# A change to a kernel

A Trainium2 kernel in Tile. Each change is traced through the code before it is run; then its result is given, and at the end why.

## The inputs

From the reference program:

~~~python
D_MODEL = 1024
BATCH = 1
SEQ = 1024
DEPTH = 1
DEC_BATCH = 8
DEC_SEQ = 16
PAST_LEN = 256
CHUNK = 64
D_MIX = D_MODEL
SSD_WIDTH = D_MIX // 2
SSD_HEAD_DIM = 64
SSD_HEADS = SSD_WIDTH // SSD_HEAD_DIM
SSD_GROUPS = 2
SSD_HPG = SSD_HEADS // SSD_GROUPS
D_STATE = 128
CONV_W = 4
CONV_DIM = SSD_WIDTH + 2 * SSD_GROUPS * D_STATE
SSD_CHUNK = CHUNK
CMLP_WIDTH = D_MIX - SSD_WIDTH
CMLP_GROUPS = 4
CMLP_GDIM = CMLP_WIDTH // CMLP_GROUPS
CMLP_CHUNK = 128
D_FF = 4 * D_MODEL
N_MOD = 6
IN_DIM = SSD_WIDTH + CONV_DIM + SSD_HEADS + 2 * CMLP_WIDTH
RMS_EPS = 1e-6
LN_EPS = 1e-5
kernel_name = 'hybrid_ssd_chunkmlp_stream_step'
_first_inputs = setup_inputs
_narrow_inputs = setup_inputs
~~~

The reference program's inputs, by name, type and shape:

~~~text
x_prompt: float32 [1, 1024, 1024]
x_sample: float32 [8, 16, 1024]
state_conv: float32 [1, 8, 3, 1024]
state_ssd: float32 [1, 8, 8, 64, 128]
c_prompt: float32 [1, 1024]
c_sample: float32 [8, 1024]
w_mod: float32 [1, 1024, 6144]
b_mod: float32 [1, 6144]
norm_g: float32 [1, 4, 1024]
w_in: float32 [1, 1024, 2568]
conv_w: float32 [1, 4, 1024]
conv_b: float32 [1, 1024]
dt_bias: float32 [1, 8]
a_log: float32 [1, 8]
d_skip: float32 [1, 8]
ssd_norm_g: float32 [1, 512]
v_ln_g: float32 [1, 512]
v_ln_b: float32 [1, 512]
w_s: float32 [1, 4, 128, 128]
b_s: float32 [1, 4, 128]
w_out: float32 [1, 1024, 1024]
w_ff1: float32 [1, 1024, 4096]
w_ff2: float32 [1, 4096, 1024]
~~~

## The kernel

This version passes the check below. Parts that the changes do not touch are left out, as marked.

~~~python
from collections import deque
import numpy as np
import concourse.bass as bass
import concourse.tile as tile
from concourse import mybir
from concourse._compat import with_exitstack
from contextlib import ExitStack
F32 = mybir.dt.float32
F32R = mybir.dt.float32r
BF16 = mybir.dt.bfloat16
AF = mybir.ActivationFunctionType
ALU = mybir.AluOpType
PSUM = bass.MemoryType.PSUM
DRAM = bass.MemoryType.DRAM
P = 128
D = 1024
KD = 8
NT = 9
GT = 3
GW = 384
# ... lines 21 to 27 stand in the diff
HT_SLOTS = {0: (0, 1), 1: (2, 3), 2: (1, 2)}
GA_SLOT = {0: 4, 1: 1, 2: 7}
YA_SLOT = {0: 8, 1: 4, 2: 3}
# ... lines 31 to 37 stand in the diff
    same = (k // 16) == (i // 16)
    c = np.zeros((P, C_N), np.float32)
    c[:, C_ID:C_ID + P] = k == i
    c[:, C_UP:C_UP + P] = k <= i
    c[:, C_US:C_US + P] = (k <= i) & same
    c[:, C_BLK:C_BLK + P] = -1.0 * same
    c[:, C_IND:C_IND + 8] = (k // 16) == np.arange(8)[None, :]
    c[:, C_SEL:C_SEL + 9] = (k % 32) == np.arange(9)[None, :]
# ... lines 46 to 49 left out
WAIT = dict(
# ... lines 51 to 59 left out
    prep2_stat=9600, prep2_stat0=0, prep2_stat1=4400, prep2_stat2=1200, rr=11700, rr0=800, rr1=13000, rr2=400,
# ... lines 61 to 64 left out
ENG = dict(p1hi=0, p2hi=0, ychi=0, yc=1, xdt=1, xw=1, xnD=1, L0=0, L1=0, sp=0, vg=0, vb=1, xr=1, S=0, rr=0, sz=1)
LO_POOL = {0, 1, 6, 7, 8, 9, 10, 11, 12, 13, 14, 15, 16, 17, 18, 19, 20, 21, 22, 24, 25, 26, 27, 28, 31, 32, 33, 35, 36, 39, 40, 41, 42, 43, 44, 46, 52, 53, 54, 55, 56, 60, 63, 64, 66, 68, 70, 72, 73, 77, 79, 80, 83, 85, 87, 89, 90, 91, 92, 93, 94, 95, 96, 97, 98, 100, 102, 103}
HI_FLIP = {2, 3, 4, 7, 10, 11, 12, 15, 16, 18, 19, 20, 21, 22, 25, 29, 33, 34, 35, 36, 38, 43, 45, 46, 54, 55, 56, 57, 59, 60, 62, 63, 67, 68, 70, 73, 75, 76, 77, 78, 80, 81, 82, 83, 84, 85, 87, 93, 94, 96, 99, 102, 103}
# ... lines 68 to 74 left out
class Task:
    def __init__(self, gen):
        self.gen = gen
        self.done = False
        self.ready = 0.0
    def step(self, now):
        if not self.done and now >= self.ready:
            try:
                self.ready = now + (next(self.gen) or 0.0)
            except StopIteration:
                self.done = True
class Lane:
    def __init__(self):
        self.q = deque()
    def add(self, gen):
        t = Task(gen)
        self.q.append(t)
        return t
    def step(self, now):
        while self.q and self.q[0].done:
# ... lines 95 to 98 left out
def tile_block(ctx, tc, io, out):
    nc = tc.nc
    pe, act, dve, pool, sync = nc.tensor, nc.scalar, nc.vector, nc.gpsimd, nc.sync
    load = sync.dma_start
    x_prompt, x_sample, x_t, c_t, vecs, w_s_t, cache_t = [
        io[n] for n in ("x_prompt", "x_sample", "x_t", "c_t", "vecs", "w_s_t", "cache_t")]
    w_mod, w_mod_a, w_xbc, w_u, w_a0, w_a, w_o, w_f1, w_ff2 = [
# ... lines 106 to 117 left out
    const = ctx.enter_context(tc.tile_pool(name="const", bufs=1))
    sp = ctx.enter_context(tc.tile_pool(name="sp", bufs=1))
    wp = ctx.enter_context(tc.tile_pool(name="wp", bufs=3))
    ps = ctx.enter_context(tc.tile_pool(name="ps", bufs=4, space=PSUM))
    dr = ctx.enter_context(tc.tile_pool(name="dr", bufs=1, space=DRAM))
    ta = ctx.enter_context(tc.tile_pool(name="ta", bufs=1))
    mix_stack = ExitStack()
    tp = mix_stack.enter_context(tc.tile_pool(name="tp", bufs=1))
    ctx.enter_context(tc.manual_schedule())
    def mmt(name):
        return ps.tile([P, 512], F32, tag="mm", name=name)
    def auxt(name):
        return ps.tile([P, 512], F32, tag="aux", name=name)
    def slot(s, shape, dtype, name):
        return sp.tile(shape, dtype, tag=f"S{s}", name=name)
    def fslot(s, shape, dtype, name):
        return sp.tile(shape, dtype, tag=f"F{s}", name=name)
    def tb(name):
        return ta.tile([P, 512], F32, tag="tb", name=name)
    def xt(name):
        return ta.tile([P, D], F32, tag="x", name=name, bufs=2)
    def gt(name):
        return ta.tile([P, 256], F32, tag="g", name=name, bufs=3)
    def sm1(name):
        return const.tile([P, 1], F32, tag="sm", name=name, bufs=20)
    laneA, laneB, laneC, laneD, laneE = [Lane() for _ in range(5)]
# ... lines 144 to 151 left out
    def run(main):
        for ns in main:
            tick(ns)
    def finish(*tasks):
        for t in tasks:
            while not t.done:
                tick(500.0)
    xs0 = [xt("x0"), xt("x1"), slot(0, [P, D], F32, "x2")]
    craw = fslot(1, [P, KD, 9], F32, "craw")
    cs = const.tile([P, C_N], F32, name="cs")
    colv = const.tile([P, 88], F32, name="colv")
    load(out=xs0[0], in_=xin(0))
    load(out=craw, in_=c_t)
    load(out=cs, in_=cst)
    for t in (1, 2):
        load(out=xs0[t], in_=xin(t))
# ... lines 168 to 171 left out
    nones = const.tile([P, P], F32, name="nones")
    pool.memset(nones, -1.0)
    mhalf = const.tile([P, 1], F32, name="mhalf")
    pool.memset(mhalf, -0.5)
    cT = const.tile([P, KD, 32], F32, name="cT")
    pool.memset(cT, 0.0)
    halo = const.tile([P, 8, 3], F32, name="halo")
    pool.memset(halo, 0.0)
    sil = fslot(2, [P, KD, 9], F32, "sil")
# ... lines 181 to 183 left out
    cwh = const.tile([P, 40], F32, name="cwh")
    b1 = const.tile([P, 8], F32, name="b1")
# ... lines 186 to 188 left out
    def split(hi, lo, src, on_act=False):
        if on_act:
            act.copy(hi, src)
        else:
            dve.tensor_copy(hi, src)
        dve.tensor_tensor(lo, src, hi.bitcast(F32), op=ALU.subtract)
# ... lines 195 to 199 left out
    def transpose4(src, name):
        pt = auxt(name)
        for k in range(4):
            pe.transpose(pt[:, P * k:P * k + P], src[:, P * k:P * k + P], ident)
        return pt
    def transpose_split(src, dst, off, name):
        v = transpose4(src, name).rearrange("p (k i) -> p k i", k=4)
        hi = dst[:, :, 0, off:off + P]
        act.copy(hi, v)
        dve.tensor_tensor(dst[:, :, 1, off:off + P], v, hi.bitcast(F32), op=ALU.subtract)
    def seq_xbc(c0=0):
        return [(w_xbc[c], 8, P) for c in range(c0, 8)]
    def seq_rest():
        return ([(w_a0[h], 4, 264) for h in range(2)] + [(w_a[0, h], 4, 256) for h in range(2)]
                + [(w_u[c], 8, P) for c in range(4)] + [(w_a[i, h], 4, 256) for i in (1, 2) for h in range(2)])
    def seq_out():
        return [(w_o[c, kp], 2, 512) for c in range(2) for kp in range(4)]
    wseq = seq_xbc(5) + seq_rest()
    for g in (1, 2):
# ... lines 219 to 233 stand in the diff
        if i < 15:
            return ("x", 5 + i) if i < 3 else ("r", i - 3)
        j = (i - 15) % 28
        if i >= 71:
            return ("o", i - 71)
        return ("x", j) if j < 8 else ("r", j - 8) if j < 20 else ("o", j - 20)
    keep_at = {}
    for i in range(n_mix):
        if i >= 7:
# ... lines 243 to 260 stand in the diff
            if i < len(wseq) - 1:
                hi, lo = [wp.tile([P, a, b], F32R, tag=n, name=f"w{n[0]}{i}") for n in ("hi", "lo")]
            else:
                hi, lo = [ta.tile([P, a, b], F32R, tag="x", name=f"w{n}x", bufs=2) for n in "hl"]
            raw = raws.pop(i)
            his[i] = (hi, lo)
            state["ns"] += 1
            if is_kept(i):
# ... lines 269 to 275 stand in the diff
            lows[i] = (lo, raw, hi)
            if i >= n_mix:
                w_low()
    def w_low(upto=10 ** 9):
# ... lines 280 to 286 stand in the diff
            d = dr.tile(list(t.shape), F32, name=f"kl{i}")
            load(out=d, in_=t.bitcast(F32))
            kept[key_of(i)] = d
    def w_next(ahead=2, lahead=3):
        i = state["nu"]
        state["nu"] += 1
        w_low()
        w_store()
        w_split(i + ahead)
        w_load(i + lahead)
        if keep_at.get(key_of(i)) == i:
            stores.append((i, his[i][1]))
        return his.pop(i)
    T_B = 3 * 163.0
    T_A = 3 * 110.0
    modT = {}
    for n in ("sh1", "G1", "sh2", "G2"):
        modT[n] = const.tile([P, KD, 9], F32, name=f"mod_{n}")
    gd = [dr.tile([9, D], F32, name=f"gd{i}") for i in range(2)]
# ... lines 306 to 308 left out
    def gate_for(i, t, gs):
        if t < 8:
            return gate[i]
        for s in range(8):
            load(out=gs[16 * s:16 * s + 16, :], in_=gd[i][1 + s].partition_broadcast(16))
        return gs
    def mod_task(rd, i, subs, scratch, pace):
        name, cj, c0, p0, col0, ng = (("sh2", 2, 72, 0, 2048, 1), ("G2", 0, 80, 64, 5120, 3))[i]
        rows, bb = scratch[:, 0:512], scratch[:, 512:1024]
        nk = len(subs) // 2
        def ld(k):
            for jj in range(2):
                load(out=subs[2 * (k % nk) + jj], in_=w_mod[P * k:P * k + P, 2048 * rd + D * jj:2048 * rd + D * jj + D])
        for k in range(nk):
            ld(k)
        for j in range(2):
            r = slice(p0 + 32 * j, p0 + 32 * j + 32)
            load(out=bb[r, :], in_=b_mod[col0 + 512 * j:col0 + 512 * j + 512].partition_broadcast(32))
        yield wait("mod_load", i)
        for k in range(KD):
            pm = auxt(f"pm{rd}{k}")
            for j in range(4):
                pe.matmul(pm[32 * j:32 * j + 32, :], cT[:, k, :],
                          subs[2 * (k % nk) + j // 2][:, 512 * (j % 2):512 * (j % 2) + 512],
                          start=True, stop=True, skip_group_check=True)
            if k + nk < KD:
# ... lines 335 to 341 left out
        for j in range(2):
            r = slice(p0 + 32 * j, p0 + 32 * j + 32)
            load(out=gg[r, :], in_=norm_g[ng, 512 * j:512 * j + 512].partition_broadcast(32))
# ... lines 345 to 347 left out
        if name == "G2":
# ... lines 349 to 351 left out
        q = slice(p0, p0 + 64)
# ... lines 353 to 355 left out
        for j in range(2):
            load(out=gd[i][:, 512 * j:512 * j + 512], in_=bb[p0 + 32 * j:p0 + 32 * j + 9, :])
    def gate_load(i):
        gate[i] = const.tile([P, D], F32, tag="gate", name=f"gate{i}")
        load(out=gate[i], in_=gd[i][0].partition_broadcast(P))
    def prep_stat(x, t, which):
        ss = sm1(f"ss{which}{t}")
        act.activation(tb(f"junk{which}{t}").bitcast(BF16), x, AF.Square, accum_out=ss)
        return rstd(ss, D, 1e-6, f"r{which}{t}")
    def modulate(h, src, t, which, half):
        G, sh = modT[f"G{which}"], modT[f"sh{which}"]
        if t < 8:
            for k in range(4):
                kk = 4 * half + k
                act.activation(h[:, k, :], src[:, k, :], AF.Identity, scale=G[:, kk, 0:1], bias=sh[:, kk, 0:1])
        else:
            v = src.rearrange("p k (s i) -> p k s i", s=8)
            h4 = h.rearrange("p k (s i) -> p k s i", s=8)
            gb = G[:, 4 * half:4 * half + 4, 1:9].unsqueeze(3).to_broadcast([P, 4, 8, 16])
            sb = sh[:, 4 * half:4 * half + 4, 1:9].unsqueeze(3).to_broadcast([P, 4, 8, 16])
            dve.tensor_tensor(h4, v, gb, op=ALU.mult)
            dve.tensor_tensor(h4, h4, sb, op=ALU.add)
    def prep_half(x, t, dst, off, half):
        pt = transpose4(x[:, 512 * half:512 * half + 512], f"pt2{t}{half}")
# ... lines 380 to 386 stand in the diff
        while GT * g not in x1ok:
            yield
        r = prep_stat(xs[0], GT * g, 2)
        yield wait("prep2_stat", g)
        dve.tensor_scalar_mul(xs[0], xs[0], r)
        yield wait("prep2_norm", g)
        for tl in range(GT):
            t = GT * g + tl
            yield from prep_half(xs[tl], t, dst, P * tl, 0)
            if tl + 1 < GT:
                while t + 1 not in x1ok:
                    yield
                r = prep_stat(xs[tl + 1], t + 1, 2)
            yield wait("prep2_next", g)
            yield from prep_half(xs[tl], t, dst, P * tl, 1)
            if tl + 1 < GT:
                dve.tensor_scalar_mul(xs[tl + 1], xs[tl + 1], r)
            if tl == 0:
                xs[2] = get(2)
            yield wait("prep2_next", g)
    hT, gA, up, sz, dtx, yT = {}, {}, {}, {}, {}, {}
    def new_hT(g):
        hT[g] = [slot(s, [P, 4, 2, GW], F32R, f"hT{g}{i}") for i, s in enumerate(HT_SLOTS[g])]
    def new_gA(g):
        gA[g] = slot(GA_SLOT[g], [P, 8, GW], F32, f"gA{g}")
    def prep1_task(g, after):
        def nat(tl):
            x = xt(f"x{GT * g + tl}")
            load(out=x, in_=xin(GT * g + tl))
            return x
        def tr(tl):
            x = xt(f"xT{GT * g + tl}").rearrange("p (k i) -> p k i", k=KD)
            load(out=x, in_=x_t[GT * g + tl])
# ... lines 420 to 429 left out
        for tl in range(GT):
            t = GT * g + tl
            pr = auxt(f"pr{t}")
            pe.matmul(pr[:, 0:P], rs[tl].to_broadcast([P, P]), ident, start=True, stop=True)
            dve.tensor_tensor(h, h, pr[:, 0:P].unsqueeze(1).to_broadcast([P, KD, P]), op=ALU.mult)
            yield wait("prep1_norm", g)
            for half in range(2):
                hh = h[:, 4 * half:4 * half + 4, :]
                modulate(hh, hh, t, 1, half)
            yield wait("prep1_split", g)
            if tl == 0:
                while not after.done:
                    yield
                new_hT(g)
            for half in range(2):
                o = slice(P * tl, P * tl + P)
                split(hT[g][half][:, :, 0, o], hT[g][half][:, :, 1, o], h[:, 4 * half:4 * half + 4, :], ENG["p1hi"])
            h = nh
            if tl == 0:
                nh = tr(2)
            yield wait("prep1_next", g)
# ... lines 451 to 465 stand in the diff
        for dst, src in ((dtb, dt_bias), (acol, a_log), (dsk, d_skip), (gss, ssd_norm_g), (vg, v_ln_g), (vb, v_ln_b),
                         (brow, b_s)):
            load(out=dst, in_=src.partition_broadcast(P))
        yield wait("set_load")
        act.activation(acol, acol, AF.Exp)
        dve.tensor_scalar_mul(acol, acol, -1.0)
        yield wait("set_pw")
        for i, U in ((0, U_p), (1, U_s)):
            dve.scalar_tensor_tensor(wsT[:, i], wsT[:, i], 0.5, U.unsqueeze(1).to_broadcast([P, 4, P]),
                                     op0=ALU.mult, op1=ALU.mult)
        yield wait("set_pcc")
        dve.tensor_scalar_mul(brow, brow, 0.5)
    late = deque()
    def flush():
        late.extend(nxt)
        nxt.clear()
        while late:
            late.popleft()()
    def gelu2(dst, src, n, name, then=None):
        a = (gt(name) if n <= 256 else tp.tile([P, 412], F32, tag="cv", name=name, bufs=3))[:, 0:n]
        act.activation(a, src, AF.Square)
        dve.scalar_tensor_tensor(a, a, 1.0 / GELU_A, src, op0=ALU.add, op1=ALU.mult)
        def second():
            act.activation(a, a, AF.Tanh, scale=GELU_S * GELU_A)
            dve.scalar_tensor_tensor(dst, a, 1.0, src, op0=ALU.add, op1=ALU.mult)
            if then is not None:
                then()
        late.append(second)
    def m_proj_a(g, n, name, evac):
        accs = [None] * GT
        for half in range(2):
            wh, wl = w_next()
            for tl in range(GT):
                if half == 0:
                    accs[tl] = mmt(f"{name}_{tl}")
                xs = hT[g][half][:, :, :, P * tl:P * tl + P]
                o = accs[tl][:, 0:n]
                for k in range(4):
                    first, last = half == 0 and k == 0, half == 1 and k == 3
                    pe.matmul(o, xs[:, k, 0], wh[:, k, :], start=first, stop=False)
                    pe.matmul(o, xs[:, k, 0], wl[:, k, :], start=False, stop=False)
                    pe.matmul(o, xs[:, k, 1], wh[:, k, :], start=False, stop=last)
                flush()
                if half == 1:
# ... lines 510 to 513 left out
    def mm3_b(out, wh, wl, xh, xl, first, last):
        pe.matmul(out, wh, xh, start=first, stop=False)
        pe.matmul(out, wh, xl, start=False, stop=False)
        pe.matmul(out, wl, xh, start=False, stop=last)
    def m_proj_b(g, name, evac):
        pb = mmt(name)
        wh, wl = w_next()
        for k in range(KD):
            xs = hT[g][k // 4]
            mm3_b(pb[:, 0:GW], wh[:, k, :], wl[:, k, :], xs[:, k % 4, 0, :], xs[:, k % 4, 1, :], k == 0, k == KD - 1)
# ... lines 524 to 530 left out
    def xbc_evac(g, ct, pb, bufs=None):
        if bufs is None:
            pre = tp.tile([P, 412], F32, tag="cv", name=f"pre{g}_{ct}", bufs=3)
            acc = tp.tile([P, 412], F32, tag="cv", name=f"cva{g}_{ct}", bufs=3)
        else:
            pre, acc = bufs
# ... lines 537 to 579 left out
        eng("vg").tensor_tensor(vt, vt, vg, op=ALU.mult)
        eng("vb").tensor_tensor(vt, vt, vb, op=ALU.add)
# ... lines 582 to 606 left out
            def f(tl, a):
                if half == 0:
                    dve.tensor_tensor(dtx[g][:, tl, :], a[:, 0:8], dtb, op=ALU.add)
                a = a[:, 8:264] if half == 0 else a[:, 0:256]
                th = gt(f"zt{g}{tl}{half}")
                act.activation(th, a, AF.Tanh, scale=0.5)
                dve.scalar_tensor_tensor(sz[g][:, tl, 256 * half:256 * half + 256], th, 1.0, a, op0=ALU.add, op1=ALU.mult)
                zdone[g] = tl + GT * half
# ... lines 615 to 646 left out
    def ssd_gates(g, d):
        x = dtx[g].rearrange("p t h -> p (t h)")
        def sm(n):
            return const.tile([P, 24], F32, tag="s24", name=f"{n}{g}", bufs=12)
# ... lines 651 to 707 left out
        rr = slot(RR_SLOT[g], [P, GT, 8, P], F32R, f"rr{g}")
        hm = cs[:, C_HM:C_HM + 24].rearrange("p (t h) -> p t h", t=GT)
        for tl in range(GT):
            eng("rr").tensor_tensor(rr[:, tl], hl.bitcast(F32).unsqueeze(1).to_broadcast([P, 8, P]),
                                    hm[:, tl, :].unsqueeze(2).to_broadcast([P, 8, P]), op=ALU.mult)
# ... lines 713 to 729 left out
        dve.scalar_tensor_tensor(xn, xn, r, gss, op0=ALU.mult, op1=ALU.mult)
        yield wait("yT", g)
        transpose_split(xn, yT[g][0], P * tl, f"yT{t}")
    def ssd_tile(g, tl, d):
        t = GT * g + tl
        smp = t == 8
        off = P * tl
        A = gA[g]
# ... lines 738 to 789 left out
                eng("S").tensor_tensor(v8(S), v8(S), bch(d["eal"], tl), op=ALU.mult)
# ... lines 791 to 847 left out
    def ssd_task(g):
# ... lines 849 to 854 left out
        yield wait("rr", g)
        for tl in range(GT):
# ... lines 857 to 862 left out
    x1d = [dr.tile([P, D], F32, name=f"x1d{t}") for t in range(NT)]
    M = {}
    def m_out(g):
        M[g] = slot(M_SLOT[g], [P, GT, D], F32, f"M{g}")
# ... lines 867 to 869 left out
        for c in range(2):
            accs = [None] * GT
            for kp in range(4):
                wh, wl = w_next()
                for tl in range(GT):
                    if kp == 0:
                        accs[tl] = mmt(f"wo{g}{c}{tl}")
                    o = accs[tl]
                    for k in range(2):
                        kk = 2 * kp + k
                        xs = yT[g][kk // 4][:, kk % 4, :, P * tl:P * tl + P]
                        pe.matmul(o, xs[:, 0], wh[:, k, :], start=(kk == 0), stop=False)
                        pe.matmul(o, xs[:, 0], wl[:, k, :], start=False, stop=False)
                        pe.matmul(o, xs[:, 1], wh[:, k, :], start=False, stop=(kk == 7))
                    if kp == 3:
                        act.copy(M[g][:, tl, 512 * c:512 * c + 512], o)
                        act.activation(tb(f"mj{g}{tl}{c}"), o, AF.Square, accum_out=sst[tl][c])
# ... lines 887 to 891 left out
    def out_task(g, sst, ready):
        def get(tl):
            x = xt(f"xr{GT * g + tl}")
            load(out=x, in_=xin(GT * g + tl))
            return x
        def stats(tl):
            pool.tensor_tensor(sst[tl][0], sst[tl][0], sst[tl][1], op=ALU.add)
            return rstd(sst[tl][0], D, 1e-6, f"mr{GT * g + tl}")
        while not ready:
            yield
        xs = [get(0), get(1), None]
        r = stats(0)
        yield wait("xr", g)
        for tl in range(GT):
            t = GT * g + tl
            gv = gate_for(0, t, xt("gs1")) if t == 8 else gate[0]
            if t == 8:
                yield wait("gs1")
            m = M[g][:, tl, :]
            dve.scalar_tensor_tensor(m, m, r, gv, op0=ALU.mult, op1=ALU.mult)
            eng("xr").tensor_tensor(m, m, xs[tl], op=ALU.add)
            if tl + 1 < GT:
                while tl + 1 not in ready:
                    yield
                r = stats(tl + 1)
            yield wait("x1", g)
            load(out=x1d[t], in_=m)
            x1ok.add(t)
            if tl == 0:
                xs[2] = get(2)
    h2, x1ok = {}, set()
# ... lines 923 to 933 stand in the diff
    def start_up():
        xT = slot(4, [P, KD, GW], F32, "xT")
        for tl in range(GT):
            x = xs0[tl]
            ss = sm1(f"ss1{tl}")
            act.activation(gt(f"junk1{tl}").bitcast(BF16), x[:, 0:512], AF.Square, accum_out=ss)
            ssb = sm1(f"ssb1{tl}")
            act.activation(gt(f"junkb1{tl}").bitcast(BF16), x[:, 512:D], AF.Square, accum_out=ssb)
            dve.tensor_tensor(ss, ss, ssb, op=ALU.add)
            r = rstd(ss, D, 1e-6, f"r1{tl}")
            dve.tensor_scalar_mul(x, x, r)
        NA = 6
        accs = [mmt(f"xs{i}") if i < 4 else auxt(f"xs{i}") for i in range(NA)]
        W = {}
        wms, pms = {}, {}
        def mms(kt, ct):
            wh, wl = W[ct]
            xs = hT[0][kt // 4]
            mm3_b(accs[ct][:, 0:GW], wh[:, kt, :], wl[:, kt, :], xs[:, kt % 4, 0, :], xs[:, kt % 4, 1, :],
                  kt == 0, kt == KD - 1)
        def ld_f(kt):
            for half in range(2):
                n = (2 * kt + half) % 5
                if kt < 2:
                    wm = wp.tile([P, 4, 2, P], F32, tag=("hi", "lo")[half], name=f"wma{kt}{half}")
                elif n < 3:
                    wm = fslot(n, [P, 4, 2, P], F32, f"wma{kt}{half}")
                else:
                    wm = xt(f"wma{kt}{half}").rearrange("p (k a c) -> p k a c", k=4, a=2)
                load(out=wm, in_=w_mod_a[kt, half])
                wms[kt, half] = wm
        raw5 = {}
        raw3 = slot(8, [P, 3, KD, P], F32, "wx")
        pieces = []
        for sl in (2, 3, 5, 7):
            blk = slot(sl, [P, 3, KD, P], F32R, f"ws{sl}")
            pieces += [blk[:, i] for i in range(3)]
        def ld_w(ct):
            if ct < 5:
                src = w_xbc[ct]
                if ct < 3:
                    raw5[ct] = raw3[:, ct]
                else:
                    raw5[ct] = wp.tile([P, KD, P], F32, tag="raw", name=f"wx{ct}", bufs=2)
                load(out=raw5[ct], in_=src)
            else:
                w_load(0)
        def split_hi(ct):
            if ct < 5:
                W[ct] = pieces[2 * ct:2 * ct + 2]
                act.copy(W[ct][0], raw5[ct])
            else:
                W[ct] = w_next(0)
        def split_lo(ct):
            if ct < 5:
                dve.tensor_tensor(W[ct][1], raw5[ct], W[ct][0].bitcast(F32), op=ALU.subtract)
# ... lines 990 to 1025 left out
        todo = []
        nw = 0
        loads = LOADS
        pos = 0
        def issue(upto):
            nonlocal pos
            while pos < min(upto, len(loads)):
                kind, i = loads[pos]
# ... lines 1034 to 1042 left out
        done = set()
        for kt in range(KD + 1):
            if kt < KD:
# ... lines 1046 to 1048 left out
            new = kt < KD and nw < nw_at[kt]
            if new:
                split_hi(nw)
            avail = [(k, c) for k in range(kt) for c in range(nw) if (k, c) not in done]
# ... lines 1053 to 1057 left out
            if kt < KD:
# ... lines 1059 to 1064 left out
            done.update(avail)
        assert len(done) == KD * NA and nw == NA
        w_split(2)
# ... lines 1068 to 1071 left out
    def evac_first(accs):
        blk = [slot(2, [P, 7, 412], F32, "cv2"), slot(3, [P, 5, 412], F32, "cv3")]
        bufs = [blk[0][:, i] for i in range(7)] + [blk[1][:, i] for i in range(5)]
        todo = [xbc_evac(0, ct, a, (bufs[2 * ct], bufs[2 * ct + 1])) for ct, a in enumerate(accs)]
        def task():
            for f in todo:
# ... lines 1078 to 1083 left out
    r7 = slot(7, [P, 3, D], F32, "modB7")
    r8 = slot(8, [P, 3, D], F32, "modB8")
    mod_tasks[0] = laneC.add(mod_task(1, 0, [r7[:, 0], r7[:, 1], r7[:, 2], r8[:, 0]], r8[:, 2], wait("modB")))
    laneB.add(prep1_task(1, evac))
    run(m_in(0, 6))
    r0 = slot(0, [P, 3, D], F32, "modC0")
    mod_tasks[1] = laneC.add(mod_task(2, 1, [r0[:, 0], r0[:, 1]], r0[:, 2], wait("modC")))
    gate_load(0)
    run(m_in(1))
    p1 = laneB.add(prep1_task(2, ssd_tasks[1]))
    finish(ssd_tasks[0], *gm_tasks[0])
    run(m_out(0))
    finish(ssd_tasks[1], p1)
    run(m_in(2))
    flags["in2"] = True
    load(out=conv_t, in_=keep)
    finish(*gm_tasks[1])
# ... lines 1101 to 1127 stand in the diff
        pos = [auxt(f"po{rnd}{t}{c}") for c in range(2)]
        order = [(d, c) for d in range(KB) for c in range(2)]
        if rnd == NR - 1 and t == NT - 1:
# ... lines 1131 to 1137 stand in the diff
            pe.matmul(pos[c], xs[:, 1], wh[:, 0, cc], start=False, stop=(d == KB - 1))
        for c in range(2):
            cc = slice(512 * c, 512 * c + 512)
            if rnd == 0:
                dve.tensor_copy(a[:, cc], pos[c])
            else:
                dve.tensor_tensor(a[:, cc], a[:, cc], pos[c], op=ALU.add)
        yield 12 * 216.0
    def fin_a(t, halves):
        a = acc[t // GT][:, t % GT, :]
        junk = tb(f"fj{t}")
        n = 2 if halves else 1
        w = D // n
        sss = []
        for c in range(n):
            ss = sm1(f"fss{t}{c}")
            act.activation(junk.bitcast(BF16)[:, 0:w], a[:, w * c:w * c + w], AF.Square, accum_out=ss)
            sss.append(ss)
        return sss
    def fin_r(t, sss):
        if len(sss) == 2:
            dve.tensor_tensor(sss[0], sss[0], sss[1], op=ALU.add)
        return rstd(sss[0], D, 1e-6, f"fr{t}")
    def fin_mul(t, r, cuts=((0, 512), (512, D))):
        a = acc[t // GT][:, t % GT, :]
        gv = gs2["s"] if t == 8 else gate[1]
        for lo, hi in cuts:
            cc = slice(lo, hi)
            dve.scalar_tensor_tensor(a[:, cc], a[:, cc], r, gv[:, cc], op0=ALU.mult, op1=ALU.mult)
    def fin_add(t, x1, cuts):
        a = acc[t // GT][:, t % GT, :]
        for lo, hi, e in cuts:
# ... lines 1170 to 1237 stand in the diff
def laid_out(inp):
    a = {n: inp[n] if n[0] == 'x' else inp[n][0] for n in _SAME}
    x = np.concatenate([inp['x_prompt'][0], inp['x_sample'].reshape(P, D)])
    a['x_t'] = x.reshape(NT, P, KD, P).transpose(0, 3, 2, 1)
    a['c_t'] = np.concatenate([inp['c_prompt'], inp['c_sample']]).reshape(9, KD, P).transpose(2, 1, 0)
    b_mod, norm_g = inp['b_mod'][0], inp['norm_g'][0]
    a['vecs'] = np.concatenate([v.reshape(-1, P) for v in (
        inp['conv_w'][0], inp['conv_b'][0], norm_g[0], norm_g[2], b_mod[0:2048], b_mod[3072:5120])]).T
    ws = inp['w_s'][0]
    a['w_s_t'] = np.stack([ws, np.tile(ws[:, :16, :16], (1, 8, 8))]).transpose(3, 0, 1, 2)
    a['cache_t'] = inp['state_conv'][0].reshape(24, KD, P).transpose(2, 1, 0)
    a['h0_t'] = inp['state_ssd'][0].reshape(8, 512, P).transpose(0, 2, 1)
    a['w_mod_a'] = inp['w_mod'][0][:, :2 * D].reshape(2, 4, P, 2, KD, P).transpose(4, 0, 2, 1, 3, 5)
    def tiles_b(w):
        return w.reshape(KD, P, -1, P).transpose(2, 1, 0, 3)
# ... lines 1253 to 1260 left out
    a['w_f1'] = tiles_b(inp['w_ff1'][0])
    a['cst'] = shape_constants()
    return {n: np.ascontiguousarray(v) for n, v in a.items()}
def kernel(**inputs):
    import concourse.bacc as bacc
    from concourse.bass_utils import run_bass_kernel_spmd
    nc = bacc.Bacc("TRN2", target_bir_lowering=False, num_devices=1)
    arrays, io = {}, {}
    for name, a in laid_out(inputs).items():
        arrays[f"in_{name}_dram"] = a
        io[name] = nc.dram_tensor(f"in_{name}_dram", a.shape, mybir.dt.from_np(a.dtype), kind="ExternalInput").ap()
    out = [nc.dram_tensor(f"out_{i}_dram", s, F32, kind="ExternalOutput").ap() for i, s in enumerate(_OUTS)]
# ... lines 1273 to 1276 left out
    conv = conv.transpose(2, 1, 0).reshape(27, D)
    return (y_p, y_s, np.ascontiguousarray(conv[24:27]).reshape(1, 1, 3, D),
            np.ascontiguousarray(ssd_p.T).reshape(1, 1, 8, 64, P),
            np.ascontiguousarray(conv[0:24]).reshape(1, 8, 3, D),
            np.ascontiguousarray(ssd_s.transpose(0, 2, 1)).reshape(1, 8, 8, 64, P), v_s)
~~~

## The check

Each version is built for the chip and then run in the instruction-level simulator with its race detector on. The run must end, and the outputs must be finite and agree with the reference within bounds. A version can fail by a data race, a semaphore race, a deadlock, NaN or inf, wrong values, a read of memory that it has not written, or a refusal by the build. The simulator fills memory that was never written with NaN and refuses most reads of bytes that still belong to an earlier tile. Tile gives a tile its slot at its first write; tiles of one tag take their slots in the order in which the code first writes them, while other ready work may be reordered; a deadlock over slots is found when the kernel is built.

## Change 1, to the kernel above

~~~diff
--- before.py
+++ after.py
@@ -21,7 +21,7 @@
 DFF = 4096
 KB = 2
 NR = DFF // (KB * P)
-NF = 2
+NG = 3
 GELU_A = 0.044715
 GELU_S = 0.7978845608028654
 C_ID, C_UP, C_US, C_BLK, C_IND, C_SEL, C_HM, C_PAR, C_N = 0, 128, 256, 384, 512, 520, 529, 553, 555
@@ -31,7 +31,7 @@
 YB_SLOT = {0: 7, 1: 0, 2: 8}
 RR_SLOT = {0: 5, 1: 5, 2: 5}
 M_SLOT = {0: 3, 1: 1, 2: 7}
-H2_SLOTS = {0: (0, 4), 1: (5, 2), 2: (3, 8)}
+H2_SLOTS = {0: (0, 4), 1: (None, 2), 2: (5, 1)}
 def shape_constants():
     k = np.arange(P)[:, None]
     i = np.arange(P)[None, :]
@@ -219,15 +219,10 @@
         wseq += seq_xbc() + seq_rest() + seq_out()
     wseq += seq_out()
     n_mix = len(wseq)
-    def seq_ff1(rnd):
-        return [(w_f1[c], 8, P) for c in range(KB * rnd, KB * rnd + KB)]
     def seq_ff2(rnd):
         return [(w_ff2[P * c:P * c + P, :].unsqueeze(1), 1, D) for c in range(KB * rnd, KB * rnd + KB)]
-    for f in (seq_ff1, seq_ff2):
-        for rnd in range(NF):
-            wseq += f(rnd)
     for rnd in range(NR):
-        wseq += seq_ff1(rnd) + seq_ff2(rnd)
+        wseq += seq_ff2(rnd)
     def key_of(i):
         if i >= n_mix:
             return None
@@ -243,18 +238,18 @@
             keep_at.setdefault(key_of(i), i)
     kept, stores = {}, []
     raws, his, lows = {}, {}, {}
-    state = dict(nl=0, ns=0, nu=0)
+    state = dict(nl=0, ns=0, nu=0, cap=n_mix)
     def is_kept(i):
         return key_of(i) is not None and keep_at[key_of(i)] < i if i >= 7 else False
     def w_load(upto):
-        while state["nl"] < min(upto + 1, len(wseq)):
+        while state["nl"] < min(upto + 1, state["cap"]):
             i = state["nl"]
             src, a, b = wseq[i]
             raws[i] = wp.tile([P, a, b], F32, tag="raw", name=f"wr{i}", bufs=2)
             load(out=raws[i], in_=src)
             state["nl"] += 1
     def w_split(upto):
-        while state["ns"] < min(upto + 1, len(wseq)):
+        while state["ns"] < min(upto + 1, state["cap"]):
             i = state["ns"]
             w_load(i)
             _, a, b = wseq[i]
@@ -269,7 +264,7 @@
                 load(out=lo.bitcast(F32), in_=kept[key_of(i)])
                 act.copy(hi, raw)
                 continue
-            if (i < n_mix) == (i in HI_FLIP):
+            if i < n_mix and i in HI_FLIP:
                 dve.tensor_copy(hi, raw)
             else:
                 act.copy(hi, raw)
@@ -280,7 +275,7 @@
         for i in sorted(lows):
             if i <= upto:
                 lo, raw, hi = lows.pop(i)
-                (pool if i in LO_POOL else dve).tensor_tensor(lo, raw, hi.bitcast(F32), op=ALU.subtract)
+                (pool if i < n_mix and i in LO_POOL else dve).tensor_tensor(lo, raw, hi.bitcast(F32), op=ALU.subtract)
     def w_store():
         while stores:
             i, t = stores.pop(0)
@@ -380,7 +375,8 @@
         h = x[:, 512 * half:512 * half + 512].rearrange("p (k i) -> p k i", k=4)
         modulate(h, pt.rearrange("p (k i) -> p k i", k=4), t, 2, half)
         yield wait("prep2_split", t // GT) if t < 8 else 300.0
-        split(dst[half][:, :, 0, off:off + P], dst[half][:, :, 1, off:off + P], h, ENG["p2hi"])
+        if dst[half] is not None:
+            split(dst[half][:, :, 0, off:off + P], dst[half][:, :, 1, off:off + P], h, ENG["p2hi"])
     def prep_group(g, dst, get):
         xs = [get(0), get(1), None]
         yield wait("prep2_load", g)
@@ -451,15 +447,15 @@
     dtb = const.tile([P, 8], F32, name="dtb")
     acol = const.tile([P, 8], F32, name="acol")
     dsk = const.tile([P, 8], F32, name="dsk")
-    gss = const.tile([P, 512], F32, name="gss")
-    vg = const.tile([P, 512], F32, name="vg")
-    vb = const.tile([P, 512], F32, name="vb")
-    wsT = const.tile([P, 2, 4, P], F32, name="wsT")
-    cache = const.tile([P, 8, 24], F32, name="cache")
+    gss = tp.tile([P, 512], F32, name="gss")
+    vg = tp.tile([P, 512], F32, name="vg")
+    vb = tp.tile([P, 512], F32, name="vb")
+    wsT = tp.tile([P, 2, 4, P], F32, name="wsT")
+    cache = tp.tile([P, 8, 24], F32, name="cache")
     keep = const.tile([P, 8, 27], F32, name="keep")
-    S = const.tile([P, 512], F32, name="S")
-    eals = const.tile([P, 8, 8], F32, name="eals")
-    brow = const.tile([P, 4, P], F32, name="brow")
+    S = tp.tile([P, 512], F32, name="S")
+    eals = tp.tile([P, 8, 8], F32, name="eals")
+    brow = tp.tile([P, 4, P], F32, name="brow")
     def setup_task():
         load(out=wsT, in_=w_s_t)
         load(out=cache, in_=cache_t)
@@ -923,11 +919,11 @@
     def prep2_task(g, keep_m, after=()):
         while not all(t.done for t in after):
             yield
-        h2[g] = [slot(s, [P, 4, 2, GW], F32R, f"h2T{g}{i}") for i, s in enumerate(H2_SLOTS[g])]
+        h2[g] = [s if s is None else slot(s, [P, 4, 2, GW], F32R, f"h2T{g}{i}") for i, s in enumerate(H2_SLOTS[g])]
         def get(tl):
             if keep_m:
                 return M[g][:, tl, :]
-            x = acc[0][:, tl, :]
+            x = A0[:, tl, :]
             load(out=x, in_=x1d[GT * g + tl])
             return x
         yield from prep_group(g, h2[g], get)
@@ -1101,27 +1097,194 @@
     run(m_out(1))
     finish(ssd_tasks[2], *gm_tasks[2])
     mix_stack.close()
-    fp = ctx.enter_context(tc.tile_pool(name="fp", bufs=1))
-    acc = [fp.tile([P, GT, D], F32, name="acc0"), None, None]
+    f1_stack = ExitStack()
+    fp = f1_stack.enter_context(tc.tile_pool(name="fp", bufs=1))
+    A0 = slot(5, [P, GT, D], F32, "A0")
     p2 = laneC.add(prep2_task(0, False))
-    p3 = laneE.add(prep2_task(1, True))
+    p3 = laneE.add(prep2_task(1, True, (p2,)))
+    tt = {}
+    TV = {}
+    def t_task(early):
+        while not (p2.done and p3.done):
+            yield
+        if early:
+            t1 = [fslot(i, [P, 2, 2, GW], F32R, f"T1{i}") for i in range(2)]
+            t2 = [fslot(2, [P, 2, 2, GW], F32R, "T20"), fp.tile([P, 2, 2, GW], F32R, tag="t2", name="T21")]
+            for n, pair in ((1, t1), (2, t2)):
+                TV[n] = [pair[k // 2][:, k % 2] for k in range(4)]
+            todo = ((1, t1), (2, t2))
+        else:
+            t3, t4 = slot(3, [P, 4, 2, GW], F32R, "T3"), slot(8, [P, 4, 2, GW], F32R, "T4")
+            for n, t in ((3, t3), (4, t4)):
+                TV[n] = [t[:, k] for k in range(4)]
+            todo = ((3, [t3]), (4, [t4]))
+        for tl in range(GT):
+            w = A0[:, tl, :].rearrange("p (k i) -> p k i", k=KD)
+            v = M[1][:, tl, :].rearrange("p (k i) -> p k i", k=KD)
+            b11, b21, b12, b22 = w[:, 0:4], w[:, 4:8], v[:, 0:4], v[:, 4:8]
+            if early:
+                dve.tensor_tensor(b22, b22, b12, op=ALU.subtract)
+                dve.tensor_tensor(b12, b12, b11, op=ALU.subtract)
+                dve.tensor_tensor(b11, b11, b22, op=ALU.add)
+                dve.tensor_tensor(b21, b21, b11, op=ALU.subtract)
+                yield 2000.0
+            src = {1: b12, 2: b11, 3: b22, 4: b21}
+            o = slice(P * tl, P * tl + P)
+            for n, ts in todo:
+                m = 4 // len(ts)
+                for j, t in enumerate(ts):
+                    split(t[:, :, 0, o], t[:, :, 1, o], src[n][:, m * j:m * j + m], True)
+                yield 1500.0
+    tt[0] = laneE.add(t_task(True))
     run(m_out(2))
-    finish(p2)
-    p4 = laneC.add(prep2_task(2, True))
+    finish(tt[0])
+    tt[1] = laneE.add(t_task(False))
+    p4 = laneC.add(prep2_task(2, True, (tt[1],)))
+    fd = [[dr.tile([P, 4, GW], F32, name=f"fd{q}{g}") for g in range(GT)] for q in range(DFF // 512)]
+    units = [(p, False, True) for p in range(NG)] + [(p, True, False) for p in range(NG)]
+    units += [(p, True, True) for p in range(NG, DFF // 256)]
+    FULL = ("A11", "S2", "S1", "S3", "A12", "A22", "S4", "A21")
+    jobs, raw1, sums, ops = [], {}, {}, {}
+    for u, (p, plain, fast) in enumerate(units):
+        names = FULL if plain and fast else FULL[:7] if fast else ("A11", "A12", "A22", "A21")
+        jobs += [(u, n) for n in names]
+    pos = dict(job=0, raw=0)
+    def f1_raw(u):
+        while pos["raw"] <= min(u, len(units) - 1):
+            v = pos["raw"]
+            for c in range(2):
+                raw1[v, c] = fp.tile([P, KD, P], F32, tag="raw1", name=f"wf{v}{c}", bufs=4)
+                load(out=raw1[v, c], in_=w_f1[2 * units[v][0] + c])
+            pos["raw"] += 1
+    def f1_prep(upto):
+        while pos["job"] < min(upto, len(jobs)):
+            u, n = jobs[pos["job"]]
+            f1_raw(u)
+            ra, rb = raw1[u, 0], raw1[u, 1]
+            a = dict(A11=ra[:, 0:4], A12=ra[:, 4:8], A21=rb[:, 0:4], A22=rb[:, 4:8])
+            def total(name, x, y, op):
+                sums[name] = fp.tile([P, 4, P], F32, tag="s", name=f"{name}_{u}", bufs=4)
+                dve.tensor_tensor(sums[name], x, y, op=op)
+            if n == "S2":
+                total("S1", a["A21"], a["A22"], ALU.add)
+                total("S2", sums["S1"], a["A11"], ALU.subtract)
+            elif n == "S3":
+                total("S3", a["A11"], a["A21"], ALU.subtract)
+            elif n == "S4":
+                total("S4", a["A12"], sums["S2"], ALU.subtract)
+            src = a[n] if n[0] == "A" else sums[n]
+            t = wp.tile([P, 2, 4, P], F32R, tag=("hi", "lo")[pos["job"] % 2], name=f"op{u}{n}")
+            split(t[:, 0], t[:, 1], src, True)
+            ops[u, n] = t
+            pos["job"] += 1
+            if n == jobs[-1][1] or pos["job"] < len(jobs) and jobs[pos["job"]][0] != u:
+                f1_raw(u + 2)
+    def ev(name):
+        return fp.tile([P, GW], F32, tag="ev", name=name, bufs=2)
+    def ev_raw(name):
+        return wp.tile([P, GW], F32, tag="raw", name=name, bufs=2)
+    def prod(bank, op, xs, first, last):
+        for k in range(4):
+            x = xs[k]
+            pe.matmul(bank, op[:, 0, k, :], x[:, 0], start=first and k == 0, stop=False, skip_group_check=True)
+            pe.matmul(bank, op[:, 0, k, :], x[:, 1], start=False, stop=False, skip_group_check=True)
+            pe.matmul(bank, op[:, 1, k, :], x[:, 0], start=False, stop=last and k == 3, skip_group_check=True)
+    def f_out(c, g, src, q=None):
+        q = src if q is None else q
+        act.activation(q, src, AF.Relu)
+        act.activation(q, q, AF.Square)
+        load(out=fd[c // 4][g][:, c % 4, :], in_=q)
+    def m_f1():
+        B11 = [h2[0][0][:, k] for k in range(4)]
+        B21 = [h2[0][1][:, k] for k in range(4)]
+        B22 = [h2[1][1][:, k] for k in range(4)]
+        at = 0
+        for u, (p, plain, fast) in enumerate(units):
+            a, b = 2 * p, 2 * p + 1
+            if plain and 2 not in G2:
+                finish(p4)
+                G2[2] = [[h2[2][i][:, k] for k in range(4)] for i in range(2)]
+            n_here = sum(1 for j in jobs if j[0] == u)
+            def take(n):
+                nonlocal at
+                at += 1
+                f1_prep(at + 5)
+                return ops[u, n]
+            if not fast:
+                W1 = auxt(f"W1{u}")[:, 0:GW]
+                prod(W1, take("A11"), G2[2][0], True, False)
+                yield 12 * 175.0
+                prod(W1, take("A12"), G2[2][1], False, True)
+                f_out(a, 2, W1, ev_raw(f"qa{u}"))
+                yield 12 * 175.0
+                W2 = auxt(f"W2{u}")[:, 0:GW]
+                prod(W2, take("A22"), G2[2][1], True, False)
+                yield 12 * 175.0
+                prod(W2, take("A21"), G2[2][0], False, True)
+                f_out(b, 2, W2, ev(f"qb{u}"))
+                yield 12 * 175.0
+                continue
+            X, Y, Z = [mmt(f"{n}{u}")[:, 0:GW] for n in "XYZ"]
+            o = take("A11")
+            prod(X, o, B11, True, True)
+            pu = ta.tile([P, 2, GW], F32, tag="x", name=f"pu{u}", bufs=2)
+            p1, u2 = pu[:, 0], pu[:, 1]
+            act.copy(p1, X)
+            if plain:
+                W1 = auxt(f"W1{u}")[:, 0:GW]
+                prod(W1, o, G2[2][0], True, False)
+            yield 12 * 175.0
+            prod(Y, take("S2"), TV[2], True, True)
+            dve.tensor_tensor(u2, p1, Y, op=ALU.add)
+            yield 12 * 175.0
+            prod(Z, take("S1"), TV[1], True, True)
+            yield 12 * 175.0
+            prod(Y, take("S3"), TV[3], False, True)
+            u3 = ev_raw(f"u3_{u}")
+            dve.tensor_tensor(u3, p1, Y, op=ALU.add)
+            dve.tensor_tensor(u3, u3, Z, op=ALU.add)
+            f_out(b, 1, u3)
+            yield 12 * 175.0
+            o = take("A12")
+            prod(X, o, B21, False, True)
+            f_out(a, 0, X, ev(f"q0{u}"))
+            if plain:
+                prod(W1, o, G2[2][1], False, True)
+                f_out(a, 2, W1, ev_raw(f"qa{u}"))
+            yield 12 * 175.0
+            o = take("A22")
+            prod(Y, o, TV[4], False, True)
+            dve.tensor_tensor(p1, p1, Y, op=ALU.add)
+            f_out(b, 0, p1)
+            if plain:
+                W2 = auxt(f"W2{u}")[:, 0:GW]
+                prod(W2, o, G2[2][1], True, False)
+            yield 12 * 175.0
+            prod(Z, take("S4"), B22, False, True)
+            dve.tensor_tensor(u2, u2, Z, op=ALU.add)
+            f_out(a, 1, u2)
+            yield 12 * 175.0
+            if plain:
+                prod(W2, take("A21"), G2[2][0], False, True)
+                f_out(b, 2, W2, ev(f"qb{u}"))
+                yield 12 * 175.0
+    G2 = {}
+    run(m_f1())
+    f1_stack.close()
+    state["cap"] = len(wseq)
+    acc = [slot(5, [P, GT, D], F32, "acc0"), slot(1, [P, GT, D], F32, "acc1"), None]
+    fq = ctx.enter_context(tc.tile_pool(name="fq", bufs=1))
+    acc[2] = fq.tile([P, GT, D], F32, name="acc2")
     gs2 = {}
-    def ff1(rnd, d, w, g, f):
-        wh, wl = w
-        pf = mmt(f"ff{rnd}{d}{g}")[:, 0:GW]
-        for k in range(KD):
-            xs = h2[g][k // 4]
-            mm3_b(pf, wh[:, k, :], wl[:, k, :], xs[:, k % 4, 0, :], xs[:, k % 4, 1, :], k == 0, k == KD - 1)
-            if k == 3:
-                yield 4 * T_B
-        q = fp.tile([P, GW], F32, tag="q", name=f"q{rnd}{d}{g}", bufs=3)
-        act.activation(q, pf, AF.Relu)
-        act.activation(q, q, AF.Square)
-        split(f[:, d, 0, :], f[:, d, 1, :], q)
-        yield 4 * T_B
+    F_SLOTS = ((7, 0, 3), (4, 8, 2))
+    fv, fraw = {}, {}
+    def f_load(q, g):
+        fraw[q, g] = fslot(g, [P, 4, GW], F32, f"fr{q}{g}")
+        load(out=fraw[q, g], in_=fd[q][g])
+    def f_split(q, g):
+        fv[q, g] = slot(F_SLOTS[q % 2][g], [P, 4, 2, GW], F32R, f"f{q}{g}")
+        r = fraw.pop((q, g))
+        split(fv[q, g][:, :, 0, :], fv[q, g][:, :, 1, :], r, True)
     def ff2(rnd, t, w2, f):
         g, tl = t // GT, t % GT
         a = acc[g][:, tl, :]
@@ -1131,7 +1294,7 @@
             order = [(d, c) for c in range(2) for d in range(KB)]
         for d, c in order:
             wh, wl = w2[d]
-            xs = f[:, d, :, P * tl:P * tl + P]
+            xs = f[:, KB * (rnd % 2) + d, :, P * tl:P * tl + P]
             cc = slice(512 * c, 512 * c + 512)
             pe.matmul(pos[c], xs[:, 0], wh[:, 0, cc], start=(d == 0), stop=False)
             pe.matmul(pos[c], xs[:, 0], wl[:, 0, cc], start=False, stop=False)
@@ -1170,68 +1333,49 @@
             cc = slice(lo, hi)
             e.tensor_tensor(x1[:, cc], x1[:, cc], a[:, cc], op=ALU.add)
             load(out=yout(t)[:, cc], in_=x1[:, cc])
-    def ff_first():
-        f = [fslot(r, [P, KB, 2, GW], F32R, f"f{r}_0") for r in range(NF)]
-        for r in range(NF):
-            for d in range(KB):
-                yield from ff1(r, d, w_next(2, 3), 0, f[r])
-        for r in range(NF):
+    def m_f2():
+        nq = DFF // 512
+        gate_load(1)
+        for g in range(GT):
+            f_load(0, g)
+        w_split(state["nu"] + 1)
+        for g in range(GT):
+            f_split(0, g)
+        xall = []
+        pend = None
+        for rnd in range(NR):
+            q, r = rnd // 2, rnd % 2
             w2 = [w_next(2, 2), w_next(1, 2)]
-            for tl in range(GT):
-                yield from ff2(r, tl, w2, f[r])
-    def ff_round(rnd, groups):
-        f = {g: fslot(g, [P, KB, 2, GW], F32R, f"f{rnd}_{g}") for g in groups}
-        for d in range(KB):
-            w = w_next(1 + d, 3)
-            for g in groups:
-                if rnd == 0 and d == 0 and g == 2:
-                    finish(p4)
-                yield from ff1(rnd, d, w, g, f[g])
-        if rnd == 0:
-            acc[2] = slot(7, [P, GT, D], F32, "acc2")
-            gate_load(1)
-        w2 = [w_next(2, 2), w_next(1, 2)]
-        for t in [GT * g + tl for g in groups for tl in range(GT)]:
-            yield from ff2(rnd, t, w2, f[t // GT])
-    def ff_last():
-        rnd = NR - 1
-        xall = [slot(i, [P, GT, D], F32, f"x1f{i}") for i in (0, 4, 5)]
-        f = [fslot(g, [P, KB, 2, GW], F32R, f"f{rnd}_{g}") for g in range(3)]
-        w1 = [w_next(1, 3), w_next(1, 2)]
-        for t in range(NT):
-            load(out=xall[t // GT][:, t % GT, :], in_=x1d[t])
-        gs2["s"] = gate_for(1, 8, slot(2, [P, D], F32, "gs2"))
-        w2 = []
-        pend = None
-        for kind, i in ((1, 0), (1, 1), (1, 2), (1, 3), (2, 0), (2, 1), (2, 2), (2, 3), (1, 4), (2, 4), (1, 5),
-                        (2, 5), (2, 6), (2, 7), (2, 8)):
-            if kind == 1:
-                yield from ff1(rnd, i % KB, w1[i % KB], i // KB, f[i // KB])
-                if i == KB - 1:
-                    w2 = [w_next(0, 0), w_next(0, 0)]
-                continue
-            yield from ff2(rnd, i, w2, f[i // GT])
-            part = fin_a(i, i == 8)
-            if pend is not None and i == 8:
-                fin_mul(*pend)
-            r = fin_r(i, part)
-            if pend is not None:
-                if i < 8:
+            last = rnd == NR - 1
+            if r == 0 and q + 1 < nq:
+                for g in range(GT):
+                    f_load(q + 1, g)
+            if rnd == NR - 2:
+                gs2["s"] = gate_for(1, 8, fslot(0, [P, D], F32, "gs2"))
+            if last:
+                xall = [slot(i, [P, GT, D], F32, f"x1f{i}") for i in F_SLOTS[(q + 1) % 2]]
+                for t in range(NT):
+                    load(out=xall[t // GT][:, t % GT, :], in_=x1d[t])
+            for t in range(NT):
+                yield from ff2(rnd, t, w2, fv[q, t // GT])
+                if r == 0 and t % GT == 1 and q + 1 < nq:
+                    f_split(q + 1, t // GT)
+                if not last:
+                    continue
+                part = fin_a(t, t == 8)
+                if pend is not None and t == 8:
                     fin_mul(*pend)
-                fin_add(pend[0], xall[pend[0] // GT][:, pend[0] % GT, :],
-                        ((0, 896, pool), (896, D, dve)) if i < 8 else ((0, 512, dve), (512, D, dve)))
-            pend = (i, r)
+                rr = fin_r(t, part)
+                if pend is not None:
+                    if t < 8:
+                        fin_mul(*pend)
+                    fin_add(pend[0], xall[pend[0] // GT][:, pend[0] % GT, :],
+                            ((0, 896, pool), (896, D, dve)) if t < 8 else ((0, 512, dve), (512, D, dve)))
+                pend = (t, rr)
         for lo, hi, e in ((0, 384, pool), (384, D, dve)):
             fin_mul(8, pend[1], ((lo, hi),))
             fin_add(8, xall[2][:, 2, :], ((lo, hi, e),))
-    def m_ff():
-        yield from ff_first()
-        finish(p3)
-        acc[1] = slot(1, [P, GT, D], F32, "acc1")
-        for rnd in range(NR - 1):
-            yield from ff_round(rnd, (1, 2) if rnd < NF else (0, 1, 2))
-        yield from ff_last()
-    run(m_ff())
+    run(m_f2())
 _SAME = ['x_prompt', 'x_sample', 'w_mod', 'b_mod', 'norm_g', 'dt_bias', 'a_log', 'd_skip', 'ssd_norm_g', 'v_ln_g',
          'v_ln_b', 'b_s', 'w_ff2']
 _OUTS = [(1, 1024, 1024), (8, 16, 1024), (P, KD, 27), (P, 512), (8, P, 512), (1, 8, 16, 512)]
~~~

### Trace

1. The diff, hunk by hunk.
 - `NF` gives way to `NG = 3`. `H2_SLOTS` becomes `{0: (0, 4), 1: (None, 2), 2: (5, 1)}`.
 - `wseq` loses the ff1 tiles. `cap=n_mix` bounds `w_load` and `w_split`, and the engine choice in split and low changes for `i >= n_mix`.
 - `prep_half` skips a `None` half.
 - `gss`, `vg`, `vb`, `wsT`, `cache`, `S`, `eals` and `brow` move from `const` to `tp`.
 - `prep2_task` reads `A0` (tag S5).
 - New `t_task` writes T1 to T4 (F0, F1, F2, `t2`, S3, S8).
 - New `m_f1` uses PSUM tags mm and aux, `wp` hi/lo/raw, `fp` raw1/s/ev, and DRAM tiles `fd`.
 - `m_f2` replaces the ff rounds. It uses S5, S1 and `fq` for `acc`, `F_SLOTS` for `fv`, and F0 to F2 for `fraw`.
 - `ff2` indexes `KB * (rnd % 2) + d`.

2. Is the algebra of the seven products right? `t_task` makes b22 = B22-B12 (T3), then b12 = B12-B11 (T1), then b11 = B11+T3 (T2), then b21 = B21-T2 (T4, negated). X = A11·B11 + A12·B21 is channel a, group 0. Y holds S2·T2, then adds S3·T3. `u3` = p1+Y+Z, with Z = S1·T1, is channel b, group 1. Y then adds A22·(B21-T2), and p1+Y is channel b, group 0. u2+Z, with S4·B22 added to Z, is channel a, group 1. All four match `f_out`'s arguments, so the algebra closes.

3. Do the PSUM groups survive reopening? X, Y and Z are separate mm tiles and W1, W2 are aux tiles. `start=first and k == 0` begins each bank once; later products have `start=False` in the same columns, whose bits are set. The Trainium skill's PSUM page says such a matmul accumulates, and allows a synchronised mid-group read. Closed.

4. Operand rings. `take` calls `f1_prep(at + 5)`. For job j (0-based) it prepares up to job j+5, that is six live tiles over hi and lo with 3 buffers each. Job j+6 reuses job j's slot and is written by the `take` after j's products, including W1's use of `o`. An op tile is 2·4·128·4 = 4096 bytes; the mix's [P, 4, 264] tile in the same tag is 4224. `raw1` has 4 buffers, two per unit; `f1_raw(u + 2)` runs only after the last split of unit u. Tag s receives S1, S2, S3, S4 per unit into 4 buffers. Names: `FULL` lists A11, S2, S1, S3, A12, A22, S4, A21, which is the order of the `take` calls. Closed.

5. Slots before `m_f1`. A0 is 3·1024·4 = 12288 bytes, as is [P, 4, 2, 384]. S5 was last held by a tile of `ssd_tasks[2]`, finished earlier. T3 and T4 go to S3 and S8, which hold `yT[2]`; the late `t_task` is added after `run(m_out(2))`, so its readers are already issued. h2[2] takes S5 and S1, and p4 waits for `tt[1]`, the last reader of A0 and M[1]. Closed as slot reuse.

6. Who writes T3 before its first read? The lines after `m_out(2)` are `finish(tt[0])`, `tt[1] = laneE.add(t_task(False))` and p4's add; then, once the helpers are defined, `run(m_f1())`. No `finish(tt[1])` is printed. `finish(p4)`, which would imply it, stands under `if plain and 2 not in G2`; units 0, 1 and 2 have `plain` False, so it first runs at unit 3.

7. `t_task(False)` by hand. p2 and p3 are done, since `tt[0]` needed them. With `todo = ((3, [t3]), (4, [t4]))` and one `yield 1500.0` per pair, the steps are:
 - step 1: T3 columns 0:128
 - step 2: T4 columns 0:128
 - step 3: T3 columns 128:256
 - step 4: T4 columns 128:256
 - step 5: T3 columns 256:384
 - step 6: T4 columns 256:384

 The tile needs five steps for T3 and six for T4.

8. Unit 0 of `m_f1` by hand. `run` does `for ns in main: tick(ns)`. Product 1 (A11), yield 2100; product 2 (S2·T2), yield 2100; product 3 (S1·T1), yield 2100; then `prod(Y, take("S3"), TV[3], False, True)`. Three ticks come between the start and this read. `take`, `f1_prep` and `mmt` tick nothing.

9. How many steps can three ticks give? The body of `tick` and the end of `Lane.step` are left out. `Task.step` advances once when `now >= self.ready` and then sets `ready` to `now + 1500`, so at one value of `now` a task advances only once. If each call to `tick` steps lane E at one time, ticks 1, 2 and 3 give steps 1, 2 and 3: T3 columns 0:256 are written and 256:384 are not. If `tick` cut its time into pieces of 500 ns, the steps would fall at 500, 2000, 3500, 5000 and 6500 ns, and the fifth would still come after 6300. Only a finer division would bring step 5 in.

10. Does the read touch those columns? `TV[3]` is `t[:, k]` for k in 0..3, and `prod` passes `x[:, 0]` and `x[:, 1]`, all 384 columns of hi and lo. Columns 256:384 of S3 then have no writer under the name T3 before this matmul is traced. Tile orders a read behind writes already traced, so nothing holds the matmul back for step 5. Those bytes were `yT[2]`'s or never written.

11. The same for T4: product 6 comes after five ticks, while step 6 is needed. With one step per tick, T4 columns 256:384 are also missing. T1 and T2 are safe through `finish(tt[0])`.

12. Remaining places. `m_f2`: `f_split` for q+1 runs at t = 1, 4, 7 of an even round and writes the `F_SLOTS` row that q-1 used, whose last reader was the round before. `xall` takes row (7+1)%2 = 0, slots 7, 0, 3, last read in round 13. `gs2` on F0 at round 14 follows the last `fraw` pop at round 12. Space: the moved tiles take 1536·4 + 4096 + 768 + 2048 + 256 + 2048 = 15360 bytes off the end phase. `fp` grows from 16896 to 6144+16384+8192+3072 = 33792, a net of about 1.5 KiB; the total cannot be formed. Weight ring: rounds hold i, i+1 and split i+2, within 3 buffers.

13. Weighing. The arithmetic, PSUM groups and rings close. The first product with T3 in unit 0 is traced after three ticks, while its last third is written in the lane's fifth step, and nothing makes `m_f1` wait for `tt[1]` before it. The doubt is the unseen body of `tick`. The forecast is a read of tile bytes not yet written, at `prod(Y, take("S3"), TV[3], False, True)`.

Verdict before the run: it reads memory that it has not written, or goes out of bounds (chance of passing: 14 in 100).

### Result

The version read memory that it had not written, or went out of bounds.

~~~text
RuntimeError: Attempt to read data for sbuf tensor T3_5504 (id: 714) accessed memory that's potentially conflicting with
  - yTa2_3902 (line 132, id: 501)
~~~

## Trying a fix

Steps 6 to 10 found this fault. The message's T3_5504 is the S3 tile read through `TV[3]`, and yTa2_3902 is the `yT[2]` half that still owns the unwritten columns. A repair can complete `tt[1]` before either T3 or T4 is read, which also covers step 11.

~~~diff
--- before.py
+++ after.py
@@ -1270,4 +1270,5 @@
                 yield 12 * 175.0
     G2 = {}
+    finish(tt[1])
     run(m_f1())
     f1_stack.close()
~~~

`finish(tt[1])` traces all six splits before any product, so both T3 and T4 are whole when read. The task waits only for p2 and p3, which are done, so it ends. No tile is added. The extra ticks move `out_task(2)` and p4 against `pu0`; `out_task` and `pu` share tag x with two buffers, so an unlucky interleaving there, or a fault in the unreached second phase, remains the risk. Chance of passing: 74 in 100.

The patched version passed the check.

The run confirms that completing `tt[1]` before `m_f1` removes the refused read; the patched version was not run on a chip. The wait cures the fault but orders more than needed: unit 0's products with A11, S2 and S1 read neither T3 nor T4, and their interleaving with the splits in the traced order is given up. By the code, a wait in unit 0 just before the T3 product would also serve. The interleaving risk over tag x did not show.

## Why change 1 failed

The rule comes from the check: the simulator refuses most reads of bytes that still belong to an earlier tile. Tile orders a read only behind writes already traced. Before the change, `finish(p2)`, `finish(p3)` and `finish(p4)` stood ahead of the first products of their groups. By the code, a chip would be harmed too: the emitted matmul would multiply leftover `yT[2]` data, with no earlier T3 write of those bytes to wait for (not run).

The trace in hindsight. Steps 6 to 10 decided it. The results bear out the outcome expected in step 9, but one advance per tick, or 500 ns pieces, was a guess at left-out lines of `tick` and `Lane.step`, and the exact count and the columns concerned stay unknown. Step 11's second gap, T4, rests on the same guess and was not shown alone; the patched version lacks it because its wait precedes both reads. The space total that step 12 could not form proved no obstacle.

To carry over. When a change hands a tile's filling to a cooperatively stepped task, count the task's steps up to the tile's last write and the ticks before its first read, and look on the first path that reads it for a wait on that task, or on a task that itself waits for it, as `finish(p4)` would have been here.
